# A change to a kernel

A Trainium2 kernel in raw Bass for eight cores. Each change is traced through the code before it is run; then its result is given, and at the end why.

## The inputs

From the reference program:

~~~python
D_MODEL = 1024
BATCH = 2
SEQ = 8192
DEPTH = 2
N_MIXERS = 2
N_ATTN_LAYERS = (DEPTH + 1) // 2
N_GMLP_LAYERS = DEPTH // 2
HEAD_DIM = 64
N_Q_HEADS = D_MODEL // HEAD_DIM
N_KV_HEADS = 4
GQA_GROUP = N_Q_HEADS // N_KV_HEADS
WINDOW = 128
ROPE_THETA = 10000.0
Q_WIDTH = N_Q_HEADS * HEAD_DIM
KV_WIDTH = N_KV_HEADS * HEAD_DIM
QKV_WIDTH = Q_WIDTH + 2 * KV_WIDTH
CHUNK = 128
GMLP_WIDTH = 2 * D_MODEL
N_SGU_GROUPS = 8
SGU_GROUP_DIM = GMLP_WIDTH // N_SGU_GROUPS
N_EXPERT_GROUPS = 4
EXPERTS_PER_GROUP = 8
TOP_K_INNER = 2
EXPERT_FF = D_MODEL // 4
N_MOD = 6
DEEPNORM_ALPHA = (2.0 * DEPTH) ** 0.25
DEEPNORM_BETA = (8.0 * DEPTH) ** -0.25
LN_EPS = 1e-5
kernel_name = "hybrid_swa_sink_gmlp_hmoe_deepnorm_adaln"
def setup_inputs(seed: int = 0) -> dict:
    key = jax.random.key(seed)
    ks = list(jax.random.split(key, 32))
    D = D_MODEL
    def nrm(i, shape, scale):
        return jax.random.normal(ks[i], shape, jnp.float32) * scale
    x = nrm(0, (BATCH, SEQ, D), 1.0)
    c = nrm(1, (BATCH, D), 1.0)
    positions = (jnp.arange(SEQ, dtype=jnp.int32)[None, :]
                 + jax.random.randint(ks[2], (BATCH, 1), 0, 4096, dtype=jnp.int32))
    ada_w = nrm(3, (DEPTH, D, N_MOD * D), 0.2 * D ** -0.5)
    ada_b = nrm(4, (DEPTH, N_MOD * D), 0.02)
    post_ln_g = 1.0 + nrm(5, (DEPTH, 2, D), 0.1)
    post_ln_b = nrm(6, (DEPTH, 2, D), 0.02)
    attn_w_qkv = nrm(7, (N_ATTN_LAYERS, D, QKV_WIDTH), D ** -0.5)
    attn_b_qkv = nrm(8, (N_ATTN_LAYERS, QKV_WIDTH), 0.02)
    attn_sinks = nrm(9, (N_ATTN_LAYERS, N_Q_HEADS), 1.0)
    attn_w_o = nrm(10, (N_ATTN_LAYERS, Q_WIDTH, D), Q_WIDTH ** -0.5 * DEEPNORM_BETA)
    attn_b_o = nrm(11, (N_ATTN_LAYERS, D), 0.02)
    gmlp_w_in = nrm(12, (N_GMLP_LAYERS, D, 2 * GMLP_WIDTH), D ** -0.5)
    gmlp_b_in = nrm(13, (N_GMLP_LAYERS, 2 * GMLP_WIDTH), 0.02)
    gmlp_sgu_ln_g = 1.0 + nrm(14, (N_GMLP_LAYERS, GMLP_WIDTH), 0.1)
    gmlp_sgu_ln_b = nrm(15, (N_GMLP_LAYERS, GMLP_WIDTH), 0.02)
    gmlp_w_s = nrm(16, (N_GMLP_LAYERS, N_SGU_GROUPS, CHUNK, CHUNK), CHUNK ** -0.5)
    gmlp_b_s = 1.0 + nrm(17, (N_GMLP_LAYERS, N_SGU_GROUPS, CHUNK), 0.1)
    gmlp_w_out = nrm(18, (N_GMLP_LAYERS, GMLP_WIDTH, D), GMLP_WIDTH ** -0.5 * DEEPNORM_BETA)
    gmlp_b_out = nrm(19, (N_GMLP_LAYERS, D), 0.02)
    moe_w_group_router = nrm(20, (DEPTH, D, N_EXPERT_GROUPS), D ** -0.5)
    moe_b_group_router = nrm(21, (DEPTH, N_EXPERT_GROUPS), 0.01)
    moe_w_expert_router = nrm(22, (DEPTH, D, N_EXPERT_GROUPS * EXPERTS_PER_GROUP), D ** -0.5)
    moe_b_expert_router = nrm(23, (DEPTH, N_EXPERT_GROUPS * EXPERTS_PER_GROUP), 0.01)
    moe_w_gate_up = nrm(24, (DEPTH, N_EXPERT_GROUPS, EXPERTS_PER_GROUP, D, 2 * EXPERT_FF), D ** -0.5)
    moe_w_down = nrm(25, (DEPTH, N_EXPERT_GROUPS, EXPERTS_PER_GROUP, EXPERT_FF, D),
                     EXPERT_FF ** -0.5 * DEEPNORM_BETA)
    return {"x": x, "c": c, "positions": positions, "ada_w": ada_w, "ada_b": ada_b,
            "post_ln_g": post_ln_g, "post_ln_b": post_ln_b,
            "attn_w_qkv": attn_w_qkv, "attn_b_qkv": attn_b_qkv, "attn_sinks": attn_sinks,
            "attn_w_o": attn_w_o, "attn_b_o": attn_b_o,
            "gmlp_w_in": gmlp_w_in, "gmlp_b_in": gmlp_b_in, "gmlp_sgu_ln_g": gmlp_sgu_ln_g,
            "gmlp_sgu_ln_b": gmlp_sgu_ln_b, "gmlp_w_s": gmlp_w_s, "gmlp_b_s": gmlp_b_s,
            "gmlp_w_out": gmlp_w_out, "gmlp_b_out": gmlp_b_out,
            "moe_w_group_router": moe_w_group_router, "moe_b_group_router": moe_b_group_router,
            "moe_w_expert_router": moe_w_expert_router, "moe_b_expert_router": moe_b_expert_router,
            "moe_w_gate_up": moe_w_gate_up, "moe_w_down": moe_w_down}
~~~

## The kernel

This version passes the check below. Parts that the changes do not touch are left out, as marked.

~~~python
import math
import numpy as np
from contextlib import ExitStack
import concourse.bass as bass
import concourse.mybir as mybir
from concourse.bass_utils import run_bass_kernel_spmd
F32 = mybir.dt.float32
BF16 = mybir.dt.bfloat16
I32 = mybir.dt.int32
AF = mybir.ActivationFunctionType
ALU = mybir.AluOpType
AX = mybir.AxisListType
NT = 16
D = 1024
# ... lines 15 to 20 left out
class Buf:
    __slots__ = ("name", "w", "r", "pw", "pr")
    every = []
    def __init__(self, name):
        Buf.every.append(self)
        self.name = name
        self.w = []
        self.r = {}
        self.pw = []
        self.pr = {}
class Sched:
# ... lines 32 to 71 left out
    def op(self, eng, fn, reads=(), writes=(), joins=(), proc=None):
        proc = proc or eng
        if self.sfx:
            base, proc = proc, proc + self.sfx
            if proc not in self.cnt:
                self._proc(proc, self.isdma[base], base)
        deps = {}
        def dep(p, v):
            if self.base[p] != "pe" or eng != "pe":
                self._add_dep(deps, p, v)
        for b in reads:
            for p, v in b.w:
                dep(p, v)
        for b in writes:
            for p, v in b.w:
                dep(p, v)
            for (p, _), v in b.r.items():
                dep(p, v)
        for b in joins:
            for p, v in b.pw:
                dep(p, v)
            for (p, _), v in list(b.pr.items()) + list(b.r.items()):
                dep(p, v)
        self.cnt[proc] += 1
        c = self.cnt[proc]
        if self.isdma[proc] and c > self.NSLOT:
            self._add_dep(deps, proc, c - self.NSLOT)
        waits = self._mk_waits(eng, deps)
        self.ops.append((eng, fn, waits, proc, c))
        for b in reads:
            b.r[(proc, (c - 1) % self.NSLOT if self.isdma[proc] else 0)] = c
        for b in writes:
            b.pw, b.pr = b.w, b.r
            b.w = [(proc, c)]
            b.r = {}
        for b in joins:
            if not self.isdma[proc]:
                b.w = [q for q in b.w if q[0] != proc]
            b.w.append((proc, c))
        return c
# ... lines 112 to 167 left out
    def emit(self):
# ... lines 169 to 178 left out
        for eng, fn, waits, proc, c in self.ops:
# ... lines 180 to 190 left out
            if fn is None:
                continue
            ins = fn(e)
            if self.isdma[proc]:
                ins.then_inc(sems[(proc, (c - 1) % self.NSLOT)], 16)
            elif c in self.needed[proc]:
                ins.then_inc(sems[proc], c - last_inc[proc])
                last_inc[proc] = c
def build(stop_after=None):
    nc = bass.Bass("TRN2", target_bir_lowering=False)
    def din(name, shape, dt=F32):
        return nc.dram_tensor(name, list(shape), dt, kind="ExternalInput").ap()
    xin = din("xin", [17 * 128, D])
    pos_d = din("pos", [128, 17], I32)
    cT_d = din("cT", [128, 8])
    ident_d = din("ident", [128, 128])
# ... lines 207 to 209 left out
    lng_d = din("post_ln_g", [4, D])
    lnb_d = din("post_ln_b", [4, D])
    lngT_d = din("post_ln_gT", [4, 128, 8])
    lnbT_d = din("post_ln_bT", [4, 128, 8])
    wqkv_d = din("attn_w_qkv", [D, 1536])
    bqkv_d = din("attn_b_qkv", [1, 1536])
    sinks_d = din("attn_sinks", [1, 16])
    wo_d = din("attn_w_o", [D, D])
# ... lines 218 to 224 left out
    bout_d = din("gmlp_b_out", [1, D])
    tokid_d = din("tokid", [128, NT], I32)
    rmask_d = din("rmask", [128, 8])
    wr_d = din("moe_wr", [2, D, 36])
    br_d = din("moe_br", [2, 1, 36])
    wmoe_d = din("moe_w", [2, 32, 128, 6144])
    rconst_d = din("rconst", [128, 76])
    ut_d = din("ut", [128, 128])
# ... lines 233 to 239 stand in the diff
    ys_d = nc.dram_tensor("ys", [8192, D], F32, kind="Internal").ap()
    out_d = nc.dram_tensor("out", [NT * 128, D], F32, kind="ExternalOutput").ap()
    es = ExitStack()
    with es:
        S = Sched(nc, es)
        for p in ("dx", "dw", "dc", "do", "dg", "ds"):
            S.dma_proc(p)
# ... lines 247 to 251 left out
        banks = [es.enter_context(nc.psum_tensor(f"bank{i}", [128, 512], F32)) for i in range(8)]
        bankbf = [b[:].bitcast(BF16) for b in banks]
        PB = [Buf(f"bank{i}") for i in range(8)]
        bank_rr = [0]
        bank_pool = [list(range(8))]
        def next_bank():
            bank_rr[0] += 1
            return bank_pool[0][bank_rr[0] % len(bank_pool[0])]
        x = sb("x", [128, NT, D])
        BX = [Buf(f"x{t}") for t in range(NT)]
        hTf = sb("hT", [128, NT * D], BF16)
# ... lines 263 to 266 left out
        A1 = sb("A1", [128, D]); A0 = sb("A0", [128, D])
        BA1, BA0 = Buf("A1"), Buf("A0")
        gtbm = sb("gtbm", [128, D]); gtbf = sb("gtbf", [128, D])
        Bgtbm, Bgtbf = Buf("gtbm"), Buf("gtbf")
        ident = sb("ident", [128, 128], BF16); Bident = Buf("ident")
        onesrow = sb("onesrow", [128, 128], BF16); Bonesrow = Buf("onesrow")
        cact_rep = sb("cact_rep", [128, 8, 128], BF16); Bcact = Buf("cact")
        ctmp = sb("ctmp", [128, 8]); Bctmp = Buf("ctmp")
        xnbf = sb("xnb", [128, 2 * D], BF16)
        xnb = [xnbf[:, i * D:(i + 1) * D] for i in range(2)]
        Bxnb = [Buf(f"xnb{i}") for i in range(2)]
        st_ = [sb(f"st{i}", [128, 2, 6]) for i in range(2)]
        mvt = sb("mvt", [128, NT, 2]); rstdt = sb("rstdt", [128, NT]); nmr_ = [sb(f"nmr{i}", [128, 1]) for i in range(2)]
# ... lines 280 to 286 stand in the diff
        eps_t = sb("eps_t", [128, 1]); Beps = Buf("eps")
        H1 = [sb(f"H1_{i}", [128, 8]) for i in range(4)]
        H0 = [sb(f"H0_{i}", [128, 8]) for i in range(4)]
        BHa = [Buf(f"Haff{i}") for i in range(4)]
        fmg = sb("fmg", [128, 8]); fmb = sb("fmb", [128, 8])
        Bfmg, Bfmb = Buf("fmg"), Buf("fmb")
        wr = [sb(f"wr{l}", [128, 8, 36], BF16) for l in range(2)]
        brr = [sb(f"brr{l}", [128, 36], BF16) for l in range(2)]
# ... lines 295 to 308 left out
        gid = [g for g, (t0, n) in enumerate(GROUPS) for _ in range(n)]
# ... lines 310 to 336 left out
        hTr = [xnb[i].rearrange("p (k c) -> p k c", k=8) for i in range(2)]
        Bout = Buf("out")
        def dma(eng, proc, out, in_, reads=(), writes=()):
            S.op(eng, lambda e: e.dma_start(out=out, in_=in_), reads=reads, writes=writes, proc=proc)
        def takes_over(dst, src):
            for d in dst:
                for s in src:
# ... lines 344 to 346 left out
        def bc_load(dst, bdst, row_ap, reads=()):
            n = row_ap.shape[-1]
            dma("sp", "dc", dst[:, 0:n], row_ap.to_broadcast([128, n]), reads=reads, writes=[bdst])
        MS = {}
        dma("pool", "dw", ident[:], ident_d, writes=[Bident])
# ... lines 352 to 357 left out
        dma("sp", "dc", ctmp[:], cT_d, writes=[Bctmp])
        dma("sp", "dc", rconst[:], rconst_d, writes=[Brconst])
        S.op("dve", lambda e: e.memset(onesm[:], 1.0), writes=[Bonesm])
        S.op("act", lambda e: e.activation(out=ctmp[:], in_=ctmp[:], func=AF.Silu), reads=[Bctmp], writes=[Bctmp])
        S.op("dve", lambda e: e.tensor_copy(out=cact_rep[:], in_=ctmp[:].unsqueeze(2).to_broadcast([128, 8, 128])),
             reads=[Bctmp], writes=[Bcact])
        def haff_combine(idx, ln_idx, sc, sh, bsrc):
            rd = bsrc
            if ln_idx is None:
                S.op("dve", lambda e: e.tensor_copy(out=H1[idx][:], in_=sc), reads=rd, writes=[BHa[idx]])
                S.op("dve", lambda e: e.tensor_copy(out=H0[idx][:], in_=sh), reads=rd, writes=[BHa[idx]])
            else:
                dma("sp", "dc", fmg[:], lngT_d[ln_idx], writes=[Bfmg])
                dma("sp", "dc", fmb[:], lnbT_d[ln_idx], writes=[Bfmb])
# ... lines 372 to 377 left out
        def make_aset(ln_idx, bias_row, gtb, bgtb, scale=ALPHA):
            bc_load(A1, BA1, lng_d[ln_idx:ln_idx + 1, :])
            bc_load(A0, BA0, lnb_d[ln_idx:ln_idx + 1, :])
            if scale != 1.0:
                S.op("dve", lambda e: e.tensor_scalar(out=A1[:], in0=A1[:], scalar1=scale, scalar2=None, op0=ALU.mult),
                     reads=[BA1], writes=[BA1])
            if bias_row is None:
                if scale != 1.0:
                    S.op("dve", lambda e: e.tensor_scalar(out=A0[:], in0=A0[:], scalar1=scale, scalar2=None, op0=ALU.mult),
                         reads=[BA0], writes=[BA0])
            else:
                vt, bvt = MS["vecT"], MS["BvecT"]
                bc_load(vt, bvt, bias_row)
                S.op("dve", lambda e: e.tensor_tensor(out=vt[:], in0=vt[:], in1=gtb[:], op=ALU.mult),
                     reads=[bvt, bgtb], writes=[bvt])
                S.op("dve", lambda e: e.scalar_tensor_tensor(out=A0[:], in0=A0[:], scalar=scale, in1=vt[:],
                                                             op0=ALU.mult, op1=ALU.add),
                     reads=[BA0, bvt], writes=[BA0])
        def router_logits(l, t, hr, bhr):
            bk = next_bank()
# ... lines 398 to 405 left out
        def vop(fn, reads=(), writes=()):
            S.op("dve", fn, reads=list(reads) + [Brs], writes=list(writes) + [Brs])
        def argmax_onehot(src, m, oh, n, riota, ot):
            g_ = src.shape[1]
            vop(lambda e: e.tensor_reduce(out=m, in_=src, axis=AX.X, op=ALU.max))
            vop(lambda e: e.tensor_tensor(out=oh, in0=src, in1=m.unsqueeze(2).to_broadcast([128, g_, n]),
                                          op=ALU.is_equal))
            vop(lambda e: e.tensor_tensor(out=oh, in0=oh, in1=riota.unsqueeze(1).to_broadcast([128, g_, n]),
                                          op=ALU.mult), reads=[Brconst])
            vop(lambda e: e.tensor_reduce(out=ot, in_=oh, axis=AX.X, op=ALU.max))
            vop(lambda e: e.tensor_tensor(out=oh, in0=oh, in1=ot.unsqueeze(2).to_broadcast([128, g_, n]),
# ... lines 417 to 422 left out
        def route_a(g):
# ... lines 424 to 435 left out
            S.op("dve", lambda e: e.tensor_tensor(out=gex, in0=gex, in1=glm.unsqueeze(2).to_broadcast([128, n, 4]),
                                                  op=ALU.subtract), reads=[Brs, bg], writes=[bg])
            vop(lambda e: e.tensor_tensor(
                out=s4.rearrange("p t (g e) -> p t g e", g=4), in0=lg[:, ts, 4:36].rearrange("p t (g e) -> p t g e", g=4),
                in1=go.unsqueeze(3).to_broadcast([128, n, 4, 8]), op=ALU.mult), reads=[Blg[g]])
# ... lines 441 to 445 left out
            for k, o in ((0, o1), (1, o2)):
                S.op("dve", (lambda k=k, o=o: lambda e: e.tensor_tensor(
                    out=oh12[:, k, ts, :].rearrange("p t (g e) -> p t g e", g=4),
                    in0=go.unsqueeze(3).to_broadcast([128, n, 4, 8]),
# ... lines 450 to 484 left out
        def route_c(g, l):
# ... lines 486 to 495 left out
            vop(lambda e: e.tensor_tensor(out=rt, in0=oh12[:, :, ts, :],
                                          in1=ps.unsqueeze(1).to_broadcast([128, 2, n, 32]), op=ALU.mult), reads=[Boh12])
            vop(lambda e: e.tensor_reduce(out=rk_, in_=rt, axis=AX.X, op=ALU.add))
            vop(lambda e: e.tensor_tensor(
                out=rt, in0=oh12[:, :, ts, :],
                in1=rconst[:, 12:44].unsqueeze(1).unsqueeze(1).to_broadcast([128, 2, n, 32]),
# ... lines 502 to 510 left out
            vop(lambda e: e.tensor_tensor(out=hi_, in0=hi_, in1=tr, op=ALU.subtract), reads=[Brconst])
# ... lines 512 to 521 left out
        def route_d(g):
            t0, n = GROUPS[g]
            for t in range(t0, t0 + n):
                for k in range(2):
                    c = k * NT + t
                    S.op("pool", (lambda t=t, c=c: lambda e: e.indirect_dma_start(
                        out=tab_d, out_offset=bass.IndirectOffsetOnAxis(ap=idx[:, c:c + 1], axis=0),
                        in_=tokid[:, t:t + 1], in_offset=None))(),
                         reads=[Btokid, Bidx[g]], writes=[Bsc[c]], proc="dg")
        def route_step(t, l):
            for d, fns in ((2, (route_d, route_w)), (1, (route_e, route_b, route_c)), (0, (route_a,))):
                u = t - d
                if 0 <= u < NT and (u == NT - 1 or gid[u + 1] != gid[u]):
                    for fn in fns:
                        if fn is route_c:
# ... lines 537 to 548 left out
        def rsqrt(dst, bdst, var, bvar):
            S.op("pool", lambda e: e.tensor_tensor(out=dst, in0=var, in1=eps_t[:], op=ALU.add),
                 reads=[bvar, Beps], writes=[bdst])
            S.op("pool", lambda e: e.tensor_tensor(out=dst, in0=dst, in1=mhalf[:], op=ALU.pow),
                 reads=[bdst, Beps], writes=[bdst])
        def ln_xhat(t, dst, bdst):
# ... lines 555 to 560 left out
            S.op("act", lambda e: e.activation(out=dst, in_=xa, func=AF.Identity, scale=rstdt[:, t:t + 1], bias=nmr[:]),
                 reads=[bxa, Brstd_[t], Bnmr], writes=[bdst])
        def affine(t):
            xa, bxa = xv[t]
            S.op("dve", lambda e: e.scalar_tensor_tensor(out=xa, in0=xa, scalar=mvt[:, t, 0:1], in1=A1[:],
                                                         op0=ALU.subtract, op1=ALU.mult),
                 reads=[bxa, Bmv_[t], BA1], writes=[bxa])
            S.op("dve", lambda e: e.scalar_tensor_tensor(out=xa, in0=xa, scalar=rstdt[:, t:t + 1], in1=A0[:],
                                                         op0=ALU.mult, op1=ALU.add),
                 reads=[bxa, Brstd_[t], BA0], writes=[bxa])
        def store_xh(t, src, bsrc):
            dma("sp", "ds", xh_d[t * 128:(t + 1) * 128, :], src, reads=[bsrc], writes=[Bxh[t]])
        def finalize_b(t, i, haff, hdst=None, bhdst=None, parked=False, on_act=4, src=None):
            bks = [next_bank(), next_bank()]
            sv, bsv = src if src is not None else (None, None) if i is None else (xnb[i], Bxnb[i])
            for k in range(8):
                if parked:
                    S.op("pe", (lambda k=k: lambda e: e.matmul(
                        banks[bks[k // 4]][:, (k % 4) * 128:(k % 4 + 1) * 128], hT[:, t, k, :], ident[:],
                        start=True, stop=True))(),
                         reads=[BH[t], Bident], writes=[PB[bks[k // 4]]])
                    continue
                S.op("pe", (lambda k=k: lambda e: e.matmul(
                    banks[bks[k // 4]][:, (k % 4) * 128:(k % 4 + 1) * 128], sv[:, k * 128:(k + 1) * 128], ident[:],
                    start=True, stop=True))(),
                     reads=[bsv, Bident], writes=[PB[bks[k // 4]]])
            hd = hT[:, t, :, :] if hdst is None else hdst
            bhd = BH[t] if bhdst is None else bhdst
            for k in range(8):
                src = banks[bks[k // 4]][:, (k % 4) * 128:(k % 4 + 1) * 128]
                w = dict(writes=[bhd]) if k == 0 else dict(joins=[bhd])
                if k < on_act:
                    S.op("act", (lambda k=k, src=src: lambda e: e.activation(
                        out=hd[:, k, :], in_=src, func=AF.Identity,
                        scale=H1[haff][:, k:k + 1], bias=H0[haff][:, k:k + 1]))(),
                         reads=[PB[bks[k // 4]], BHa[haff]], **w)
                else:
                    S.op("dve", (lambda k=k, src=src: lambda e: e.tensor_scalar(
                        out=hd[:, k, :], in0=src, scalar1=H1[haff][:, k:k + 1], scalar2=H0[haff][:, k:k + 1],
                        op0=ALU.mult, op1=ALU.add))(),
                         reads=[PB[bks[1]], BHa[haff]], **w)
        def dump_and_end():
            for t in range(NT):
                dma("sp", "do", out_d[t * 128:(t + 1) * 128, :], x[:, t, :], reads=[BX[t]], writes=[Bout])
            S.wait_all("sp", [Bout])
# ... lines 606 to 620 left out
        def moe_conv(l):
            ex = next(conv[l], None)
            if ex is not None:
                dma("pool", "dw", wb_d[l, ex], wmoe_d[l, ex], writes=[Bwb[l][ex]])
        def moe_load(l, ex):
            v, b = wslot(l, ex)
            if ex in CAST[l]:
                dma("sp", "ds", v, wb_d[l, ex], reads=[Bwb[l][ex]], writes=[b])
            else:
                dma("pool", "dw", v, wmoe_d[l, ex], writes=[b])
        def ov_load(l, ex):
            dma("pool", "dw", W[:, (ex % 4) * 6144:(ex % 4 + 1) * 6144], wmoe_d[l, ex], writes=[BW[ex % 4]])
        def moe_fold(ex):
            _, wdn = moe_views(ex % 4)
            S.op("pool", lambda e: e.tensor_tensor(out=wdn, in0=wdn, in1=gtbf[:].unsqueeze(1).to_broadcast([128, 2, D]),
                                                   op=ALU.mult), reads=[BW[ex % 4], Bgtbf], writes=[BW[ex % 4]])
        stg1 = [a[:].bitcast(BF16).rearrange("p (k n) -> p k n", k=8) for a in (A1, A0)]
        Bstg1 = [BA1, BA0]
        def ada_issue(l, j, nb, buf, bbuf):
            dma("pool", "dw", buf.rearrange("p k n -> p (k n)"), adaP_d[l, j, nb], writes=[bbuf])
        def ada_consume(l, j, nb, buf, bbuf, bias, bbias, then):
            bk = next_bank()
# ... lines 643 to 647 left out
                         reads=[Bcact, bbuf], writes=[PB[bk]])
            c = j * 8 + nb * 2
            S.op("dve", lambda e: e.scalar_tensor_tensor(
                out=adfm[:, c:c + 2], in0=banks[bk][:, 0:2], scalar=(0.0 if j in (0, 3) else 1.0),
                in1=bias[:, c:c + 2], op0=ALU.add, op1=ALU.add), reads=[PB[bk], bbias], writes=[Badfm[j]])
            if nb < 3:
                return
            if j in (0, 3):
# ... lines 656 to 662 stand in the diff
                    allow_slow_non_contiguous=True),
                     reads=[Badfm[j]], writes=[Bmod[r]], proc="dc")
            if then is not None:
                then()
        def mods_rest(bias0, bbias0):
            chunks = [(l, j, nb) for l, j in ((0, 5), (1, 1), (1, 0), (1, 4), (1, 3), (1, 2), (1, 5)) for nb in range(4)]
            def issue(n):
                l, j, nb = chunks[n]
# ... lines 671 to 673 left out
            for n in range(len(chunks)):
                l, j, nb = chunks[n]
                b, bb = (bias0, bbias0) if l == 0 else (adabT, BadabT)
# ... lines 677 to 682 left out
        with esA:
# ... lines 684 to 694 left out
            boT = sb("boT", [128, 8]); BboT = Buf("boT")
            bhi = sb("bhi", [128, 8]); bhi16 = sb("bhi16", [128, 8], BF16); Bbhi = Buf("bhi")
# ... lines 697 to 712 left out
            borow, Bborow = gtf16[:, 1024:2048], Buf("borow")
# ... lines 714 to 724 left out
            gtrow, Bgtrow = A1[:], BA1
# ... lines 726 to 733 left out
            def early_consume(n, then=None):
                ada_consume(0, *early[n], *spot[n], adab0, Badab0, then)
            def x_load(t):
                if t >= 6:
                    takes_over([BX[t]], [Bch_x[t - 6]])
                dma("sp", "dx", x[:, t, :], xin[(t + 1) * 128:(t + 2) * 128, :], writes=[BX[t]])
            S.op("dve", lambda e: e.memset(bqkv[:], 0.0), writes=[Bbqkv])
            S.op("dve", lambda e: e.memset(kpad[:], 0.0), writes=[Bkpad])
            for i in range(3):
                S.op("dve", (lambda i=i: lambda e: e.memset(Vaug[i][:], 1.0))(), writes=[BV[i]])
            dma("sp", "dc", posi, pos_d, writes=[Bpos])
            dma("sp", "dc", invf, invf_d, writes=[Binvf])
# ... lines 746 to 752 stand in the diff
            dma("sp", "dc", adabT[:], adabT_d[1], writes=[BadabT])
            S.op("dve", lambda e: e.memset(slots[:], 0), writes=[Bslots])
            dma("sp", "dc", tab_d.rearrange("(p n) o -> p (n o)", p=128), slots[:], reads=[Bslots], writes=Bsc)
            x_load(0); x_load(1)
            dma("pool", "dw", bqkv[0:1, :], bqkv_d, writes=[Bbqkv])
            for n in range(8):
                early_issue(n)
            for h in range(2):
                dma("pool", "dw", Wqkv[:, 4 * h:4 * h + 4, :],
                    wqkv_d[h * 512:(h + 1) * 512, :].rearrange("(k p) n -> p k n", p=128), writes=[BWqkv[h]])
            for t in range(2, 6):
                S.op("sp", (lambda t=t: lambda e: e.dma_start(out=x[:, t, :], in_=xin[(t + 1) * 128:(t + 2) * 128, :]))(),
                     reads=[BWqkv[0]], writes=[BX[t]], proc="dx")
            dma("pool", "dw", maskb[:], masks_d.rearrange("m p n -> p m n"), writes=[Bmask])
            for n in range(8, 12):
                early_issue(n)
            for h in range(2):
                dma("pool", "dw", Wo[:, 4 * h:4 * h + 4, :],
# ... lines 771 to 773 left out
            dma("pool", "dw", utm[:], ut_d, writes=[Butm])
            for l in range(2):
                dma("pool", "dw", brr[l][0:1, :], br_d[l], writes=[Bwr[l]])
                dma("pool", "dw", wr[l][:], wr_d[l].rearrange("(k p) n -> p k n", p=128), writes=[Bwr[l]])
            S.op("dve", lambda e: e.tensor_copy(out=posf, in_=posi), reads=[Bpos], writes=[Bpos])
            S.op("dve", lambda e: e.tensor_tensor(out=ang, in0=posf.unsqueeze(2).to_broadcast([128, 17, 32]),
                                                  in1=invf.unsqueeze(1).to_broadcast([128, 17, 32]), op=ALU.mult),
                 reads=[Bpos, Binvf], writes=[Bang])
            def sin_of(dst, bdst, shift):
                if shift != 0.0:
                    S.op("dve", lambda e: e.tensor_scalar(out=dst[:], in0=ang, scalar1=shift, scalar2=None, op0=ALU.add),
                         reads=[Bang], writes=[bdst])
                    a_src, ba = dst[:], bdst
# ... lines 787 to 791 left out
                S.op("dve", lambda e: e.scalar_tensor_tensor(out=dst[:], in0=kf, scalar=-C1, in1=a_src,
                                                             op0=ALU.mult, op1=ALU.add), reads=[Bkf, ba], writes=[bdst])
                S.op("dve", lambda e: e.scalar_tensor_tensor(out=dst[:], in0=kf, scalar=-C2, in1=dst[:],
                                                             op0=ALU.mult, op1=ALU.add), reads=[Bkf, bdst], writes=[bdst])
                S.op("dve", lambda e: e.tensor_scalar(out=dst[:], in0=dst[:], scalar1=3.1415925, scalar2=-3.1415925,
                                                      op0=ALU.min, op1=ALU.max), reads=[bdst], writes=[bdst])
                S.op("act", lambda e: e.activation(out=dst[:], in_=dst[:], func=AF.Sin), reads=[bdst], writes=[bdst])
# ... lines 799 to 803 left out
            with ExitStack():
                def pro_copy(t):
                    if t < NT:
                        src, bsrc = (xh, Bqk32) if t < 0 else (x[:, t, :], BX[t])
                        S.op("act", lambda e: e.activation(out=xb, in_=src, func=AF.Copy), reads=[bsrc], writes=[Bxb])
                def pro(t):
                    if t < 0:
                        finalize_b(t, None, 0, hdst=hTh, bhdst=BhTh, src=(xb, Bxb))
                    elif t < NT:
                        finalize_b(t, None, 0, src=(xb, Bxb))
                def X1(t):
# ... lines 815 to 830 left out
                    for nb, bk in qb:
                        if nb < 2:
                            S.op("act", (lambda nb=nb, bk=bk: lambda e: e.activation(
                                out=qk32[:, nb * 8:(nb + 1) * 8, :], in_=banks[bk][:].rearrange("p (h d) -> p h d", d=64),
                                func=AF.Copy))(), reads=[PB[bk]], writes=[Bqk32])
                        else:
                            S.op("act", (lambda bk=bk: lambda e: e.activation(
                                out=qk32[:, 16:20, :], in_=banks[bk][:, 0:256].rearrange("p (h d) -> p h d", d=64),
                                func=AF.Copy))(), reads=[PB[bk]], writes=[Bqk32])
                            S.op("act", (lambda bk=bk: lambda e: e.activation(
                                out=vcur[:, :, 0:64], in_=banks[bk][:, 256:512].rearrange("p (h d) -> p h d", d=64),
                                func=AF.Copy))(), reads=[PB[bk]], writes=[bvcur])
                def rope(t):
# ... lines 844 to 848 left out
                    cb = cosT[:, tt, :].unsqueeze(1).to_broadcast([128, nh, 32])
                    sbc = sinT[:, tt, :].unsqueeze(1).to_broadcast([128, nh, 32])
# ... lines 851 to 854 left out
                    if not halo:
                        S.op("dve", lambda e: e.tensor_tensor(out=rot[:, 0:16, 0:32], in0=tA[:, 0:16, :], in1=tB[:, 0:16, :],
                                                              op=ALU.subtract), reads=[BtA, BtB], writes=[Brot])
                    for half in range(2):
                        S.op("dve", (lambda half=half: lambda e: e.tensor_tensor(
                            out=kpad[:, :, half, half * 64:half * 64 + 32], in0=tA[:, 16:20, :], in1=tB[:, 16:20, :],
                            op=ALU.subtract))(), reads=[BtA, BtB], writes=[Bkpad])
# ... lines 862 to 872 left out
                def X2k(t):
                    cur = (t + 1) % 2
                    tb = [next_bank(), next_bank()]
                    for v in range(8):
                        S.op("pe", (lambda v=v: lambda e: e.matmul(
                            banks[tb[v // 4]][:, (v % 4) * 128:(v % 4 + 1) * 128], kpad[:, v // 2, v % 2, :], ident[:],
                            start=True, stop=True))(),
                             reads=[Bkpad, Bident], writes=[PB[tb[v // 4]]])
                    for hb in range(2):
                        S.op("act", (lambda hb=hb: lambda e: e.activation(
                            out=kT[cur][:, hb * 4:(hb + 1) * 4, :], in_=banks[tb[hb]][:].rearrange("p (v c) -> p v c", v=4),
                            func=AF.Copy))(), reads=[PB[tb[hb]]], writes=[BkT[cur]])
                def X2q(t):
                    tb = [next_bank(), next_bank()]
                    for j in range(8):
                        S.op("pe", (lambda j=j: lambda e: e.matmul(
                            banks[tb[j // 4]][:, (j % 4) * 128:(j % 4 + 1) * 128], rot2[:, j * 128:(j + 1) * 128], ident[:],
                            start=True, stop=True))(),
                             reads=[Brot, Bident], writes=[PB[tb[j // 4]]])
# ... lines 892 to 895 left out
                def Y1(t, between):
# ... lines 897 to 904 left out
                    def scores(g):
                        pi = g % 2
                        for blk, (ktile, bkt, mi) in enumerate([(kT[prv], BkT[prv], 2 if first_tile else 1),
# ... lines 908 to 910 left out
                            S.op("pe", (lambda bk=bk, mi=mi: lambda e: e.matmul(
                                banks[bk][:].rearrange("p (a c) -> p a c", a=4), ident[:],
                                maskb[:, mi, :].unsqueeze(1).to_broadcast([128, 4, 128]), start=True, stop=False))(),
                                 reads=[Bident, Bmask], writes=[PB[bk]])
# ... lines 915 to 923 left out
                    def pv(g):
                        pi = g % 2
                        for i in range(4):
# ... lines 927 to 929 left out
                            for blk, (vt, bvt) in enumerate([(vprv, bvprv), (vcur, bvcur)]):
# ... lines 931 to 934 left out
                    def norm(b3):
# ... lines 936 to 943 left out
                        S.op("dve", lambda e: e.tensor_tensor(
                            out=ao[:, hs:hs + n, :], in0=ov[:, :, 0:64],
                            in1=dent[:, hs:hs + n].unsqueeze(2).to_broadcast([128, n, 64]), op=ALU.mult),
# ... lines 947 to 957 left out
                def Y2a(t):
                    tb = [next_bank(), next_bank()]
                    for j in range(8):
                        S.op("pe", (lambda j=j: lambda e: e.matmul(
                            banks[tb[j // 4]][:, (j % 4) * 128:(j % 4 + 1) * 128], ao2[:, j * 128:(j + 1) * 128], ident[:],
                            start=True, stop=True))(),
                             reads=[Bao, Bident], writes=[PB[tb[j // 4]]])
                    for hb in range(2):
                        S.op("act", (lambda hb=hb: lambda e: e.activation(
                            out=aoT[:, hb * 4:(hb + 1) * 4, :], in_=banks[tb[hb]][:].rearrange("p (v c) -> p v c", v=4),
                            func=AF.Copy))(), reads=[PB[tb[hb]]], writes=[BaoT])
                def Y2b(t):
                    for nb in range(2):
                        bk = 4 + nb
                        for k in range(8):
                            S.op("pe", (lambda k=k, nb=nb, bk=bk: lambda e: e.matmul(
                                banks[bk][:], aoT[:, k, :], Wo[:, k, nb * 512:(nb + 1) * 512], start=(k == 0), stop=False))(),
                                 reads=[BaoT, BWo_[k // 2]], writes=[PB[bk]])
                        S.op("pe", (lambda nb=nb, bk=bk: lambda e: e.matmul(
                            banks[bk][:], sel2[:], borow[:, nb * 512:(nb + 1) * 512], start=False, stop=True))(),
                             reads=[Bsel2, Bborow], writes=[PB[bk]])
# ... lines 979 to 999 stand in the diff
                    w = Wo[:, 2 * k2:2 * k2 + 2, :]
                    S.op("pool", lambda e: e.tensor_tensor(
                        out=w, in0=w, in1=gtrow.unsqueeze(1).to_broadcast([128, 2, D]), op=ALU.mult),
                         reads=[BWo_[k2], Bgtrow], writes=[BWo_[k2]])
                for n in range(8):
                    early_consume(n)
                for n in range(8):
# ... lines 1007 to 1010 left out
                X1(-1); rope(-1)
                X1(0)
                X2k(-1)
                rope(0)
                pro_copy(1); pro(1)
                X2k(0); X2q(0)
                pro_copy(2); pro(2)
# ... lines 1018 to 1036 stand in the diff
                        next(job1, None)
                    if t >= 2:
                        moe_conv(0)
                    if t == NT - 1:
                        takes_over(BW[0:2], BWqkv)
                        moe_load(0, 0); moe_load(0, 1)
# ... lines 1043 to 1050 stand in the diff
                        takes_over(BW[2:4], BWo_ + BkT + BPT)
# ... lines 1052 to 1061 stand in the diff
                        for n in range(8, NT):
                            x_load(n)
                    if t == 1:
                        job1 = mods_rest(adab0, Badab0)
                        next(job1)
                    if 0 <= t - 1 < NT:
                        ln_stats(t - 1)
                    if 0 <= t - 2 < NT:
                        router_logits(0, t - 2, hTr[t % 2], Bxnb[t % 2])
                    if 0 <= t - 1 < NT:
                        ln_xhat(t - 1, hTf[:, (t - 1) * D:t * D], BH[t - 1])
                        store_xh(t - 1, hTf[:, (t - 1) * D:t * D], BH[t - 1])
                    route_step(t - 2, 0)
                    if t == NT - 1:
                        for _ in job1:
                            pass
                        make_aset(0, None, None, None)
                    if t == NT:
                        takes_over([Bgtbf], [Bxb, Bborow])
                        bc_load(gtbf, Bgtbf, mod_d[3:4, :], reads=[Bmod[3]])
# ... lines 1082 to 1084 left out
            att_bufs = [Bcos, Bsin, BhTh, Bbqkv, Besink, Bmask, Badab0, Brm, Bsel2, BboT, Bbhi, Bqk32, Brot, BtA, BtB, Bkpad, Bdent] + BV
# ... lines 1086 to 1097 left out
        def moe_overflow(l, haff):
# ... lines 1099 to 1103 left out
            actT = [xnb[i][:, 0:256].rearrange("p (j c) -> p j c", j=2) for i in range(2)]
            BactT = [Buf(f"oactT{i}") for i in range(2)]
            S.region(f"ov{l}", flag[0:1, l:l + 1], Bflag)
            for t in range(NT):
                if l == 1:
                    dma("sp", "dx", x[:, t, :], xd_d[t * 128:(t + 1) * 128, :], reads=[Bxd[t]], writes=[BX[t]])
                dma("sp", "ds", hTf[:, t * D:(t + 1) * D], xh_d[t * 128:(t + 1) * 128, :], reads=[Bxh[t]], writes=[BH[t]])
# ... lines 1111 to 1113 left out
            S.op("dve", lambda e: e.memset(A1[:], 1.0), writes=[BA1])
            S.op("dve", lambda e: e.memset(A0[:], 0.0), writes=[BA0])
            for t in range(NT):
                finalize_b(t, None, haff, parked=True)
            wov = rb[:].rearrange("p (k t) -> p k t", k=2)
            S.op("dve", lambda e: e.tensor_tensor(out=wov, in0=wraw, in1=wsel[:], op=ALU.subtract),
# ... lines 1120 to 1147 left out
            def TR(i):
                si = i % 2
                bk = TB[si]
                for j in range(2):
                    S.op("pe", (lambda j=j: lambda e: e.matmul(
                        banks[bk][:, j * 128:(j + 1) * 128], actb[si][:, j * 128:(j + 1) * 128], ident[:],
                        start=True, stop=True))(),
                         reads=[Bact[si], Bident], writes=[PB[bk]])
                S.op("act", lambda e: e.activation(out=actT[si], in_=banks[bk][:, 0:256].rearrange("p (j c) -> p j c", j=2),
                                                   func=AF.Copy), reads=[PB[bk]], writes=[BactT[si]])
# ... lines 1158 to 1182 left out
            if l == 1:
                for t in range(NT):
                    dma("sp", "dx", xd_d[t * 128:(t + 1) * 128, :], x[:, t, :], reads=[BX[t]], writes=[Bxd[t]])
# ... lines 1186 to 1190 left out
        def moe_phase(l, haff, hook):
            ysb = ysb2 + [Z[:, 3776:5824].rearrange("p (j d) -> p j d", j=2)]
            moe_overflow(l, haff)
            dma("sp", "ds", slots[:, 0:64], tab_d[0:8192, :].rearrange("(p n) o -> p (n o)", p=128),
                reads=Bsc, writes=[Bslots])
            def load_rows(e_):
                for j in range(2 if e_ < 32 else 0):
                    w = dict(writes=[Bhrow[e_ % 4]]) if j == 0 else dict(joins=[Bhrow[e_ % 4]])
                    S.op("pool", (lambda j=j: lambda e: e.indirect_dma_start(
                        out=hrow[e_ % 4][:, j, :], out_offset=None, in_=xh_d,
                        in_offset=bass.IndirectOffsetOnAxis(ap=slots[:, 2 * e_ + j:2 * e_ + j + 1], axis=0)))(),
                         reads=[Bslots] + Bxh, proc="dg", **w)
            def T(e_, half):
                i = e_ % 2
                for b2 in range(2):
                    for k2 in range(2):
                        k = half * 4 + b2 * 2 + k2
                        for j in range(2):
                            S.op("pe", (lambda k=k, j=j, b2=b2, k2=k2: lambda e: e.matmul(
                                banks[b2][:, k2 * 256 + j * 128:k2 * 256 + (j + 1) * 128],
                                hrow[e_ % 4][:, j, k * 128:(k + 1) * 128], ident[:], start=True, stop=True))(),
                                 reads=[Bhrow[e_ % 4], Bident], writes=[PB[b2]])
                for b2 in range(2):
                    for k2 in range(2):
                        k = half * 4 + b2 * 2 + k2
                        src = banks[b2][:, k2 * 256:(k2 + 1) * 256]
                        if b2 == 0:
                            S.op("act", (lambda k=k, src=src: lambda e: e.activation(
                                out=hTe[i][:, k, :], in_=src, func=AF.Identity,
                                scale=H1[haff][:, k:k + 1], bias=H0[haff][:, k:k + 1]))(),
                                 reads=[PB[b2], BHa[haff]], writes=[BhTe[i][k]])
                        else:
                            S.op("dve", (lambda k=k, src=src: lambda e: e.tensor_scalar(
# ... lines 1224 to 1624 left out
        S.wait_all("sp", [Bout])
# ... lines 1626 to 1727 left out
~~~

## The check

Each version is built for the chip and then run in the instruction-level simulator with its race detector on. The run must end, and the outputs must be finite and agree with the reference within bounds. A version can fail by a data race, a semaphore race, a deadlock, NaN or inf, wrong values, a read of memory that it has not written, or a refusal by the build. The simulator fills memory that was never written with NaN and refuses most reads of bytes that still belong to an earlier tile.

## Change 1, to the kernel above

~~~diff
--- before.py
+++ after.py
@@ -233,7 +233,7 @@
     xh_d = nc.dram_tensor("xh", [NT * 128, D], BF16, kind="Internal").ap()
     xd_d = nc.dram_tensor("xd", [NT * 128, D], F32, kind="Internal").ap()
     tab_d = nc.dram_tensor("tab", [8192 + 4096, 1], I32, kind="Internal").ap()
-    mod_d = nc.dram_tensor("mod", [6, D], F32, kind="Internal").ap()
+    mod_d = nc.dram_tensor("mod", [4, D], F32, kind="Internal").ap()
     adaP_d = din("adaP", [2, 6, 4, 128, 2048])
     adabT_d = din("adabT", [2, 128, 48])
     wb_d = nc.dram_tensor("wb", [2, 32, 128, 6144], BF16, kind="Internal").ap()
@@ -280,7 +280,7 @@
         Bst_ = [Buf(f"st{i}") for i in range(2)]; Bmv_ = [Buf(f"mv{t}") for t in range(NT)]
         Brstd_ = [Buf(f"rstd{t}") for t in range(NT)]
         adfm = sb("adfm", [128, 48]); adabT = sb("adabT", [128, 48])
-        Badfm, BadabT, Bmod = [Buf(f"adfm{j}") for j in range(6)], Buf("adabT"), [Buf(f"mod{i}") for i in range(6)]
+        Badfm, BadabT, Bmod = [Buf(f"adfm{j}") for j in range(6)], Buf("adabT"), [Buf(f"mod{i}") for i in range(4)]
         Bnmr_ = [Buf(f"nmr{i}") for i in range(2)]
         fin_i = [0]
         mhalf = sb("mhalf", [128, 1])
@@ -656,7 +656,7 @@
                 i = 2 * l + j // 3
                 haff_combine(i, i - 1 if i else None, adfm[:, (j + 1) * 8:(j + 2) * 8],
                              adfm[:, j * 8:(j + 1) * 8], [Badfm[j + 1], Badfm[j]])
-            if j in (2, 5):
+            if j in (2, 5) and (l, j) != (0, 2):
                 r = 2 * (1 - l) + j // 3
                 S.op("sp", lambda e: e.dma_start(
                     out=mod_d[r].rearrange("(k p) -> p k", p=128), in_=adfm[:, j * 8:(j + 1) * 8],
@@ -746,7 +746,6 @@
             dma("sp", "dc", adab0[:], adabT_d[0], writes=[Badab0])
             dma("sp", "dc", rm[:], rmask_d, writes=[Brm])
             dma("sp", "dc", boT[:], boT_d, writes=[BboT])
-            S.op("dve", lambda e: e.memset(borow, 0.0), writes=[Bborow])
             bc_load(esink, Besink, sinks_d)
             dma("sp", "dx", xh, xin[0:128, :], writes=[Bqk32])
             dma("sp", "dc", tokid[:], tokid_d, writes=[Btokid])
@@ -979,21 +978,40 @@
                         S.op("dve", (lambda nb=nb, bk=bk: lambda e: e.scalar_tensor_tensor(
                             out=x[:, t, nb * 512:(nb + 1) * 512], in0=x[:, t, nb * 512:(nb + 1) * 512], scalar=ALPHA,
                             in1=banks[bk][:], op0=ALU.mult, op1=ALU.add))(), reads=[BX[t], PB[bk]], writes=[BX[t]])
-                def row_store(r, src, bsrc):
-                    S.op("sp", lambda e: e.dma_start(out=mod_d[r].rearrange("(k p) -> p k", p=128), in_=src,
-                                                     allow_slow_non_contiguous=True),
-                         reads=[bsrc], writes=[Bmod[r]], proc="dc")
+                def row_of(lhs, blhs, dst, bdst):
+                    for nb in range(2):
+                        bk = next_bank()
+                        for k in range(4):
+                            for i, a in enumerate(lhs):
+                                S.op("pe", (lambda k=k, a=a, i=i: lambda e: e.matmul(
+                                    banks[bk][:, k * 128:(k + 1) * 128], a[:, 4 * nb + k, :], ident[:],
+                                    start=(i == 0), stop=(i == len(lhs) - 1)))(),
+                                     reads=[blhs, Bident], writes=[PB[bk]])
+                        S.op("act", (lambda nb=nb, bk=bk: lambda e: e.activation(
+                            out=dst[:, nb * 512:(nb + 1) * 512], in_=banks[bk][:], func=AF.Copy))(),
+                             reads=[PB[bk]], writes=[bdst])
+                def halves(src, bsrc):
+                    S.op("dve", lambda e: e.tensor_copy(out=bhi16[:], in_=src), reads=[bsrc], writes=[Bbhi])
+                    S.op("dve", lambda e: e.tensor_copy(out=bhi[:], in_=bhi16[:]), reads=[Bbhi], writes=[Bbhi])
+                    S.op("dve", lambda e: e.tensor_tensor(out=src, in0=src, in1=bhi[:], op=ALU.subtract),
+                         reads=[bsrc, Bbhi], writes=[bsrc])
                 def gate_row():
-                    bc_load(A1, BA1, mod_d[2:3, :], reads=[Bmod[2]])
-                    S.op("dve", lambda e: e.tensor_tensor(out=boT[:], in0=boT[:], in1=adfm[:, 16:24], op=ALU.mult),
+                    gh = A0[:].bitcast(BF16).rearrange("p (i k c) -> p i k c", i=2, k=8)
+                    bl = xnb[0].rearrange("p (k c) -> p k c", k=8)
+                    g8 = adfm[:, 16:24]
+                    S.op("dve", lambda e: e.tensor_tensor(out=boT[:], in0=boT[:], in1=g8, op=ALU.mult),
                          reads=[BboT, Badfm[2]], writes=[BboT])
-                    S.op("dve", lambda e: e.tensor_copy(out=bhi16[:], in_=boT[:]), reads=[BboT], writes=[Bbhi])
-                    S.op("dve", lambda e: e.tensor_copy(out=bhi[:], in_=bhi16[:]), reads=[Bbhi], writes=[Bbhi])
-                    S.op("dve", lambda e: e.tensor_tensor(out=boT[:], in0=boT[:], in1=bhi[:], op=ALU.subtract),
-                         reads=[BboT, Bbhi], writes=[BboT])
-                    row_store(4, bhi[:], Bbhi)
-                    row_store(5, boT[:], BboT)
-                    dma("pool", "dw", borow[0:2, :], mod_d[4:6, :], reads=Bmod[4:6], writes=[Bborow])
+                    halves(g8, Badfm[2])
+                    S.op("dve", lambda e: e.tensor_copy(out=gh[:, 0], in_=bhi16[:].unsqueeze(2).to_broadcast([128, 8, 128])),
+                         reads=[Bbhi], writes=[BA0])
+                    S.op("dve", lambda e: e.tensor_copy(out=gh[:, 1], in_=g8.unsqueeze(2).to_broadcast([128, 8, 128])),
+                         reads=[Badfm[2]], writes=[BA0])
+                    row_of([gh[:, 0], gh[:, 1]], BA0, A1, BA1)
+                    S.op("dve", lambda e: e.memset(bl, 0.0), writes=[Bxnb[0]])
+                    halves(boT[:], BboT)
+                    S.op("dve", lambda e: e.tensor_copy(out=bl[:, :, 0], in_=bhi16[:]), reads=[Bbhi], writes=[Bxnb[0]])
+                    S.op("dve", lambda e: e.tensor_copy(out=bl[:, :, 1], in_=boT[:]), reads=[BboT], writes=[Bxnb[0]])
+                    row_of([bl], Bxnb[0], borow, Bborow)
                     for k2 in range(4):
                         fold(k2)
                 def fold(k2):
@@ -1018,19 +1036,25 @@
                 pro_copy(3); pro(3)
                 takes_over(Blg + [Brs, Boh12, Bwraw, Bv12] + Bgw, [Bang, Bki, Bkf, Bpos, Binvf])
                 job1 = None
+                def fin(t):
+                    finalize_b(t, None, 1, hdst=hTr[t % 2], bhdst=Bxnb[t % 2], parked=True, on_act=4)
                 for t in range(NT + 4):
                     def between(g):
                         if g == 0:
                             if t >= 1:
                                 Y2a(t - 1)
-                        if g == 1 and job1 is not None:
+                        if g == 1 and t == 0:
+                            for n in range(8, 12):
+                                early_consume(n, gate_row if n == 11 else None)
+                            x_load(6); x_load(7)
+                        if g == 1 and 0 <= t - 2 < NT:
+                            fin(t - 2)
+                        if g == 2 and job1 is not None:
                             next(job1, None)
                         if g == 2 and t + 1 < NT:
                             X2k(t + 1)
                     if t + 1 < NT:
                         X1(t + 1)
-                    if 0 <= t - 2 < NT:
-                        finalize_b(t - 2, None, 1, hdst=hTr[t % 2], bhdst=Bxnb[t % 2], parked=True, on_act=8)
                     if t + 1 < NT:
                         rope(t + 1)
                     if job1 is not None:
@@ -1043,8 +1067,11 @@
                     if t < NT:
                         Y1(t, between)
                         pro_copy(t + 4); pro(t + 4)
-                    elif t - 1 < NT:
-                        Y2a(t - 1)
+                    else:
+                        if t - 1 < NT:
+                            Y2a(t - 1)
+                        if t - 2 < NT:
+                            fin(t - 2)
                     if 0 <= t - 1 < NT:
                         Y2b(t - 1)
                     if t == NT:
@@ -1052,10 +1079,6 @@
                         moe_load(0, 2); moe_load(0, 3)
                     if t + 1 < NT:
                         X2q(t + 1)
-                    if t == 0:
-                        for n in range(8, 12):
-                            early_consume(n, gate_row if n == 11 else None)
-                        x_load(6); x_load(7)
                     if t == 1:
                         for n in range(12, 20):
                             early_consume(n)
~~~

### Trace

1. The hunks in order:
 - `mod_d` goes from 6 rows to 4, and `Bmod` from 6 entries to 4.
 - `ada_consume` no longer stores the row for (l, j) = (0, 2).
 - The memset of `borow` is removed.
 - `row_store` is replaced by `row_of` (PE matmuls against `ident` into two `next_bank()` banks, then an ACT copy) and by `halves`. `gate_row` now builds `gh` in `A0`, `bl` in `xnb[0]`, and fills `A1` and `borow` on chip.
 - `fin(t)` wraps `finalize_b` with `on_act=4` and moves into `between(1)`. `job1` moves to g == 2.
 - The drain branch `t >= NT` runs `Y2a` and then `fin`.
 - The early consumes 8..11, `gate_row` and `x_load(6)`, `x_load(7)` move from the end of trip t = 0 into `between(1)` of that trip.

2. Are four rows of `mod_d` enough? `r = 2 * (1 - l) + j // 3` gives 3 for (0,5), 0 for (1,2) and 1 for (1,5). Row 2 belonged to (0,2), which is now skipped, and its printed reader, the old `bc_load(A1, ...)`, is gone. The visible remaining load uses `mod_d[3:4, :]`. These indices fit.

3. Who writes `borow` without the memset? The matmul computes out[c, p'] = the sum over p of a[p, c] * ident[p, p'], which is a[p', c]. With `bl` zero except at c = 0 and c = 1, all 128 output rows are defined: row 0 is the high half, row 1 the low half, the rest zero. The copy covers all 128 partitions. As intended, every byte that `sel2` contracts over would be written.

4. Is the split sound? `halves(src)` writes bf16(src) to `bhi16`, its fp32 form to `bhi`, and leaves the residual in `src`. `boT` is multiplied by `g8` before `halves(g8, Badfm[2])` destroys it. `bhi16` is copied into `gh[:, 0]` before the second `halves` rewrites it, and each op lists `Bbhi`. Sizes: `A0` is 4096 bytes, or 2048 bf16, which is 2 x 8 x 128. In the first call each 128-column slice takes a start=True matmul and one accumulating matmul, back to back. Start clears the bits of the whole bank, but earlier slices are already complete, so their data stays.

5. Could `A0` or `xnb[0]` still hold live data? Both writes are tracked by `BA0` and `Bxnb[0]`. `fin` first uses `hTr[0]` at t = 2, well after `gate_row` at t = 0. The list `spot` is left out; the old code already overwrote `A1` after chunk 11, but for `A0` the printed lines do not settle whether a chunk is pending there.

6. When does a matmul lambda of `row_of` run? `op` only stores it: `self.ops.append((eng, fn, waits, proc, c))`. The call is in `emit`: `ins = fn(e)`, after the whole build has traced. So a name that the lambda does not bind as a default is read at its final value. The lambda is
 `lambda k=k, a=a, i=i: lambda e: e.matmul(banks[bk][:, ...], a[:, 4 * nb + k, :], ...)`.
 It binds `k`, `a` and `i`. It does not bind `bk` or `nb`, which are loop locals of `row_of`, changed between trips of `for nb in range(2)`. Immediately calling the outer lambda does not help, because the inner one still closes over those two cells.

7. By hand for the first call, with banks P for nb = 0 and Q for nb = 1. At emit time nb = 1 and bk = Q for all matmuls of that call. Trip nb = 0, k = 0..3: the output is Q columns k*128, the operand is a[:, 4 + k, :], while the bookkeeping says `writes=[PB[P]]`. Trip nb = 1 repeats the same writes into Q. Bank P gets nothing from this call.
 The ACT copy does bind both: `lambda nb=nb, bk=bk`. For nb = 0 it copies P to `dst[:, 0:512]`; for nb = 1 it copies Q to `dst[:, 512:1024]`. So the upper half is right, and the lower half is whatever P held before.

8. Does other code show the same unbound use harmlessly? `Y2b` binds `k=k, nb=nb, bk=bk`. `finalize_b` and `ada_consume` leave `bks` and `bk` unbound, but there each is set once per call, so its own cell never changes. `row_of` sets its pair twice per call, so the difference is real.

9. What does stale P hold? The pool changes are in lines left out. Banks cycle through earlier prologue matmuls, and the latest early consumes write just columns 0 and 1. The stale data is mostly old transposes: written and finite as far as the printed uses go, but not the gate.
 In the first call it becomes `A1[:, 0:512]`, that is `gtrow`, and `fold` multiplies half of `Wo`'s columns by it. In the second call it becomes `borow[:, 0:512]`. `Y2b` then adds both into x for every tile. LayerNorm cannot undo a wrong gate per channel.

10. Does the mislabelled bank also make a race? The nb = 0 matmuls write Q while waiting on P's history. Their operands wait for DVE's `gh` or `bl`, which follow DVE's reads of the banks of early consumes 8..11. If Q is one of those banks, its reader has finished. If the pool is another size, an ACT reader of Q could still be running. This depends on unseen pool lines. The ACT copy of P itself follows P's earlier PE writer, and later users of P are held by `PB[P]`.

11. Remaining places. In `fin`, with `on_act=4`, ACT reads only `bks[0]` and DVE only `bks[1]`; the listed read `PB[bks[1]]` matches k = 4..7. `BHa[1]` comes from chunks 12..19 at t = 1, before the first `fin` at t = 2. The drain gives `fin(14)` at t = 16 and `fin(15)` at t = 17, before `router_logits` in each. `job1` is still emptied at t = NT - 1. All of these hold.

12. Weighing: the late binding of `bk` and `nb` acts on every schedule and puts stale finite numbers into half the gate and half the bias row. A race on bank Q is possible only under some pool layout, and NaN only if an unseen bank held it. The forecast is finite but wrong outputs.

Verdict before the run: it gives wrong values (chance of passing: 3 in 100).

### Result

The version failed with a data race.

~~~text
PsumBankConflict: PSUM bank conflict (core 0): PE WRITE(bank7) and the earlier Activation READ(bank7) both use PSUM bank 7, partitions 0-31, and nothing orders them: the earlier instruction is Activation instruction #50 and engine PE is only synchronized with Activation instructions through #47.
Prior Instruction I-829 : ACT Activation out=[dt.float32@sb4_A1_set:[[1024, 128], [1, 512]]] in=[dt.float32@bank7_set:[[512, 128], [1, 512]], 0, 1, 0] func=ActivationFunctionType.Copy  update:S[s_act]+=2
Current Instruction I-851 :  PE Matmult out=[dt.float32@bank7_set:[[512, 128], [1, 128]]] in=[dt.bfloat16@sb8_ident_set:[[128, 128], [1, 128]], dt.bfloat16@sb12_xnb_set+512:[[2048, 128], [1, 128]]] start_tensor_calc=True stop_tensor_calc=True tile_size=(128, 128) tile_position=(0, 0) 
~~~

## Trying a fix

Steps 6, 7 and 10 name this fault. In the second `row_of`, PE I-851 takes the final `nb` (operand `xnb+512`) and `bk` (bank7), while its waits cover another bank, so Activation #50's copy into `A1` is unordered. Binding both names at definition is needed.

~~~diff
--- before.py
+++ after.py
@@ -984,5 +984,5 @@
                         for k in range(4):
                             for i, a in enumerate(lhs):
-                                S.op("pe", (lambda k=k, a=a, i=i: lambda e: e.matmul(
+                                S.op("pe", (lambda k=k, a=a, i=i, nb=nb, bk=bk: lambda e: e.matmul(
                                     banks[bk][:, k * 128:(k + 1) * 128], a[:, 4 * nb + k, :], ident[:],
                                     start=(i == 0), stop=(i == len(lhs) - 1)))(),
~~~

Each matmul now writes the bank it lists in `PB[bk]` and reads the slices of its own half, so both the order against the ACT copies and the lower halves of `A1` and `borow` come right. No storage or count is added. The remaining risk is a hidden fault at the new place of `gate_row`: a pending chunk in `A0`, or a pool bank still in use inside `Y1`. Both rest on left-out lines, and a pass is likely. Chance of passing: 85 in 100.

The patched version passed the check.

The run confirms that binding both names cures the fault, with its order taken from the bookkeeping already present; it was not run on a chip. No order is added beyond what `writes=[PB[bk]]` asks for, and nothing of the change is given up. The forecast's doubts about `A0` and a pool bank inside `Y1` were guesses at left-out lines, and the pass bears neither out. No other printed helper needs the same mend.

## Why change 1 failed

The deciding rule comes from the code: a semaphore wait is built from the `PB` entry in `writes`, while the bank written is whatever `bk` holds when `emit` runs `ins = fn(e)`. Before the change, all three rows went through `mod_d` by DMA, row 2 from `ada_consume` and rows 4 and 5 from `row_store`, so no bank was in play in turning them into rows. A chip is harmed too: the Trainium skill's PSUM page says that a TensorE write against a ScalarE read in one bank and quadrant at the same time collides, and the wrong halves follow on any schedule (not run).

The trace in hindsight. Steps 6 and 7 have the cause; the outcome went wrong in steps 10 and 12. Step 10 tested the mislabelled write by name only against the readers of the early consumes and left any other ACT reader to the unseen pool lines. It never tried the nearest reader in the diff: the ACT copies of the first `row_of` call, against the matmuls of the second. Those wait for `bl`, made by DVE from `boT`, and nothing in that chain waits for the copy into `A1`.

The closing claim of step 10, that later users of P are held by `PB[P]`, is therefore false: matmuls of the second call reach the first call's P under another bank's entry. The message shows it: bank 7 is read for `A1[:, 0:512]`, so it is P of the first call, and it is also the final `bk` of the second. The claim that Q's reader has finished if Q is a bank of the early consumes does not hold for the second call either, since an ACT copy of the first call may have read that bank since. `Y2b` fixing `bk = 4 + nb` already hinted that the rotating pool is smaller than eight, so an early reuse deserved a trial.

Step 12 put the certain wrong values first. The race detector stops at the unordered access, while values are compared only after the run ends, so a race reached on the way outranks them. Step 5 left `A0` open; the patched version still writes it and passed.

To carry over. When a loop adds deferred instructions, check that each closure binds every name that it uses and the loop changes later; where a bank name is late-bound, test the bank really written against the most recent readers, including those of the preceding call of the same helper.
